# A change to a kernel

A Trainium2 kernel in raw Bass. Each change is traced through the code before it is run; then its result is given, and at the end why.

## The inputs

From the reference program:

~~~python
D_MODEL = 1024
BATCH = 1
SEQ = 128
DEPTH = 2
DEC_BATCH = 1
DEC_SEQ = 256
PAST_LEN = 128
GRID_W = 64
EPS = 1e-6
NEG_BIG = -1e30
ATTN_QBLK = 128
A_HEADS = 4
A_DIM = 32
ROPE_BASE = 10000.0
B_HEADS = 4
B_DK = 64
B_DV = 64
B_CHUNK = 32
C_HEADS = 4
C_DIM = 64
NA_WIN_H = 8
NA_WIN_W = 16
NA_QW = 16
NA_KW = NA_QW + NA_WIN_W
D_GROUPS = 4
D_GROUP_DIM = 64
A_W = A_HEADS * 2 * A_DIM
B_KW = B_HEADS * B_DK
B_VW = B_HEADS * B_DV
C_W = C_HEADS * C_DIM
D_W = D_GROUPS * D_GROUP_DIM
MIX_W = A_W + B_VW + C_W + D_W
PROJ_SPLITS = (A_W, A_W, A_W, B_KW, B_KW, B_KW, B_VW, B_VW, C_W, C_W, C_W, D_W)
PROJ_W = 3 * A_W + 3 * B_KW + 2 * B_VW + 3 * C_W + D_W
N_EXPERTS = 16
N_GROUPS = 4
TOP_K = 2
D_EXPERT = 512
kernel_name = "hybrid_dit_prefix_step"
_drawn_inputs = setup_inputs
def setup_inputs(seed: int = 0) -> dict:
    key = jax.random.key(seed)
    ks = jax.random.split(key, 26)
    f32 = jnp.float32
    nrm = lambda k, shape, s: jax.random.normal(k, shape, f32) * s
    return {
        "x_prompt": nrm(ks[0], (BATCH, SEQ, D_MODEL), 1.0),
        "x_sample": nrm(ks[1], (DEC_BATCH, DEC_SEQ, D_MODEL), 1.0),
        "cache_diff_k": nrm(ks[2], (DEC_BATCH, DEPTH, A_HEADS, PAST_LEN, 2 * A_DIM), 1.0),
        "cache_diff_v": nrm(ks[3], (DEC_BATCH, DEPTH, A_HEADS, PAST_LEN, 2 * A_DIM), 1.0),
        "cache_na_k": nrm(ks[4], (DEC_BATCH, DEPTH, C_HEADS, PAST_LEN, C_DIM), 1.0),
        "cache_na_v": nrm(ks[5], (DEC_BATCH, DEPTH, C_HEADS, PAST_LEN, C_DIM), 1.0),
        "state_hgrn": nrm(ks[6], (DEC_BATCH, DEPTH, 2, B_HEADS, B_DK, B_DV), 0.5),
        "c": nrm(ks[7], (DEC_BATCH, D_MODEL), 1.0),
        "c_ctx": nrm(ks[8], (D_MODEL,), 1.0),
        "norm1_g": 1.0 + nrm(ks[9], (DEPTH, D_MODEL), 0.05),
        "norm2_g": 1.0 + nrm(ks[10], (DEPTH, D_MODEL), 0.05),
        "ada_w": nrm(ks[11], (DEPTH, D_MODEL, 6 * D_MODEL), 0.5 * D_MODEL ** -0.5),
        "ada_b": nrm(ks[12], (DEPTH, 6 * D_MODEL), 0.02),
        "w_in": nrm(ks[13], (DEPTH, D_MODEL, PROJ_W), D_MODEL ** -0.5),
        "w_out": nrm(ks[14], (DEPTH, MIX_W, D_MODEL), MIX_W ** -0.5),
        "diff_lambda": nrm(ks[15], (DEPTH, 4, A_DIM), 0.1),
        "diff_subln_g": 1.0 + nrm(ks[16], (DEPTH, 2 * A_DIM), 0.05),
        "hgrn_lb_logits": nrm(ks[17], (DEPTH, 2, B_KW), 0.5),
        "hgrn_norm_g": 1.0 + nrm(ks[18], (DEPTH, B_DV), 0.05),
        "na_rpb": nrm(ks[19], (DEPTH, C_HEADS, 2 * NA_WIN_H - 1, 2 * NA_WIN_W - 1), 0.5),
        "router_w": nrm(ks[20], (D_MODEL, N_EXPERTS), D_MODEL ** -0.5),
        "router_b": nrm(ks[21], (N_EXPERTS,), 0.01),
        "moe_w_gate": nrm(ks[22], (DEPTH, N_EXPERTS, D_MODEL, D_EXPERT), D_MODEL ** -0.5),
        "moe_w_up": nrm(ks[23], (DEPTH, N_EXPERTS, D_MODEL, D_EXPERT), D_MODEL ** -0.5),
        "moe_w_down": nrm(ks[24], (DEPTH, N_EXPERTS, D_EXPERT, D_MODEL), D_EXPERT ** -0.5),
        "final_norm_g": 1.0 + nrm(ks[25], (D_MODEL,), 0.05),
    }
def setup_inputs(seed=0):
    import zlib
    import numpy as np
    out = dict(_drawn_inputs(seed))
    spreads = {}
    factors = {'state_hgrn': 8.0, 'hgrn_norm_g': 4.049}
    for name, (base, spread) in spreads.items():
        noise = np.random.default_rng([zlib.crc32(name.encode()), seed]).standard_normal(out[name].shape)
        drawn = base * np.exp(spread * noise) if base else spread * noise
        out[name] = __import__('jax').numpy.asarray(drawn.astype(out[name].dtype))
    for name, factor in factors.items():
        out[name] = (out[name] * factor).astype(out[name].dtype)
    return out
~~~

## The kernel

This version passes the check below. Parts that the changes do not touch are left out, as marked.

~~~python
import math
from contextlib import ExitStack
import numpy as np
import concourse.bass as bass
from concourse import mybir
F32 = mybir.dt.float32
U32 = mybir.dt.uint32
ALU = mybir.AluOpType
ACT = mybir.ActivationFunctionType
AX = mybir.AxisListType.X
P = 128
D = 1024
KC = D // P
L = 2
NT = 3
T = NT * P
H = 4
HP = 2
GRID_W = 64
EPS = 1e-6
NE = 16
FE = 512
FC = FE // P
BANKS = 8
SLOTS = 4
BLK = 4096
LEVELS = [64, 32, 16, 8, 4, 2, 1]
NLEV = len(LEVELS)
GRAM = 2 * NLEV + 1
DCOLS = 2 * NLEV * P + 4 * P + 2
TINY = 2.0 ** -60
RPB_H, RPB_W = 15, 31
RPER = 2 * GRID_W - 1
ADA_FIRST = [0, 1, 2, 3]
# ... lines 35 to 42 stand in the diff
BETWEEN = [[(l, j) for j in ADA_REST] for l in range(L)]
AHEAD = [[(l + 1, j) for j in ADA_FIRST if l + 1 < L] for l in range(L)]
PRE = [[("ada", 0, j) for j in ADA_FIRST if l == 0] + [("win", l, j) for j in WIN_ORDER[:-1]]
# ... lines 46 to 48 left out
BLOCK_NO = {blk: FIRST_BLOCK[l] + n for l in range(L) for n, blk in enumerate(PRE[l])}
MOD_ORDER = [(0, j) for j in ADA_FIRST] + [blk for l in range(L) for blk in BETWEEN[l] + AHEAD[l]]
MOD_BANK = 7
assert all(j % 4 == n % 4 for n, (_, j) in enumerate(MOD_ORDER))
assert all(len(p) % SLOTS == 0 for p in PRE) and 3 * NE % SLOTS == 0 and 3 * EXP_PER_BODY % SLOTS == 0
# ... lines 54 to 67 left out
def filler(l, at):
    kind, i = at
# ... lines 70 to 111 left out
        for job in layer_jobs(l):
# ... lines 113 to 116 left out
        for b, kind in enumerate(EJOBS):
# ... lines 118 to 120 left out
def hybrid_step(nc, x_prompt, x_sample, cache_diff_k, cache_diff_v, cache_na_k, cache_na_v, state_hgrn, ada_w, ada_b,
# ... lines 122 to 125 left out
    with ExitStack() as ctx:
        def sb(name, shape, dt=F32):
            return ctx.enter_context(nc.sbuf_tensor(name, shape, dt))
        def sem(name):
            return ctx.enter_context(nc.semaphore(name))
        ring = sb("ring", [P, SLOTS, BLK])
# ... lines 132 to 134 left out
        big = sb("big", [P, 7168])
        dbuf = sb("dbuf", [P, 2 * DCOLS])
# ... lines 137 to 153 left out
        lst = sb("lst", [P, NE, 4], U32)
        lsto = sb("lsto", [P, 4], U32)
        pay = sb("pay", [P, NT, 2, 4], U32)
        slotu = sb("slotu", [P, NT, 2], U32)
        ovt = sb("ovt", [1, 1 + 2 * MAXOV], mybir.dt.int32)
        rtmp = sb("rtmp", [P, 512])
        small = sb("small", [P, 290])
        ps = ctx.enter_context(nc.psum_tensor("ps", [P, BANKS, 512], F32))
        def carve(buf, at, *shape):
            names = "abcde"[:len(shape)]
            v = buf[:, at:at + int(np.prod(shape))]
            if len(shape) == 1:
                return v
            return v.rearrange(f"p ({' '.join(names)}) -> p {' '.join(names)}", **dict(zip(names, shape)))
        def strided(v, offset, *dims):
            return bass.AP(v.tensor, v.offset + offset, [list(v.ap[0])] + [list(d) for d in dims])
        tok = carve(big, 0, NT, PTOK)
        cqT = carve(big, NT * PTOK, HP, T)
        ckT = carve(big, NT * PTOK + HP * T, HP, 4 * P)
        xn = carve(big, 0, NT, D)
        htok = carve(big, 0, NT, D)
# ... lines 175 to 183 stand in the diff
            return v.rearrange("p (q a k) -> p q k a", q=4, k=KC)
        yr = carve(big, 0, NT, 2, D)
        junk = carve(big, 2 * NT * D, D)
# ... lines 187 to 193 left out
        Z = carve(dbuf, 0, 2, HP, T)
        E = carve(dbuf, 2 * HP * T, 2, HP, T)
        F = carve(dbuf, 4 * HP * T, 2, HP, T)
        dec = [dbuf[:, u * DCOLS:(u + 1) * DCOLS] for u in range(2)]
        prob = carve(dbuf, 0, 2, 2, T)
        wmix = carve(dbuf, 4 * T, 2, T)
        scb = carve(dbuf, 6 * T, 2, T)
        wT = carve(dbuf, 8 * T, 2, T)
# ... lines 202 to 212 stand in the diff
        nkout = carve(rtmp, 0, H, 64)
        stout = carve(gate[:, 1, :], 0, HP, 2, 64)
        o = [0]
# ... lines 216 to 219 left out
        ident = cst(P)
# ... lines 221 to 265 left out
        cnt, novv, pin, pexc, ex2 = (rtr(NE) for _ in range(5))
# ... lines 267 to 272 left out
        full = [sem(f"bank{b}_filled") for b in range(BANKS)]
        free = [sem(f"bank{b}_read_out") for b in range(BANKS)]
        landed = [sem(f"slot{s}_landed") for s in range(SLOTS)]
        d_x, d_const, d_par, d_row, d_out = (sem(n) for n in ("x_landed", "consts_landed", "params_landed", "rows_landed", "outputs_stored"))
        d_st, d_y = sem("scan_states_stored"), sem("y_stored")
        d_tabs = sem("masks_and_records_landed")
        d_skew = sem("skew_rows_written")
        d_tab, d_hrow, d_slot, d_lst = (sem(n) for n in ("table_cleared", "hidden_rows_stored", "slots_scattered", "slot_lists_landed"))
        d_yr = [sem(f"expert_rows_landed{t}") for t in range(NT)]
        d_g = [sem(f"gathered{i}") for i in range(2)]
        d_sc = [sem(f"expert_rows_stored{i}") for i in range(2)]
        s_sel, s_pay, s_ovt = (sem(n) for n in ("choices_ready", "slots_ready", "overflow_table_ready"))
        sync_passed, pool_passed = sem("sync_passed"), sem("pool_passed")
        ov = [{k: sem(f"ov{l}_{k}") for k in ("weights_landed", "tensor", "vector", "scalar", "list_landed", "gathered", "stored")} for l in range(L)]
        table = nc.dram_tensor("slot_table", (NE * T, 4), U32, kind="Internal").ap()
        hrow = nc.dram_tensor("hidden_rows", (T, D), F32, kind="Internal").ap()
        yrow = nc.dram_tensor("expert_rows", (2 * T, D), F32, kind="Internal").ap()
        skew = nc.dram_tensor("skew_rows", (L * H * RPB_H, GRID_W, RPER), F32, kind="Internal").ap()
        d_cache, d_state, d_bias, d_fin = (sem(n) for n in ("cache_landed", "state_landed", "bias_landed", "final_gain_landed"))
        ch_dve, ch_act, ch_pool = (sem(n) for n in ("vector_step", "scalar_step", "pool_step"))
        s_expc, s_sc, s_lbl, s_lbe = (sem(n) for n in ("exp_c_ready", "silu_c_ready", "init_exponents_ready", "init_exps_ready"))
        s_ss, s_ms, s_ln, s_xn = (sem(n) for n in ("sumsq_ready", "meansq_ready", "rstd_guess_ready", "xnorm_ready"))
        s_mod, s_e, s_f, s_lf = (sem(n) for n in ("modulation_ready", "exp_z_ready", "forget_ready", "log_forget_ready"))
# ... lines 296 to 302 stand in the diff
            b, nth = place[job]
            return b, nth + i
        def begin(pe, job, i=0):
            b, nth = bank(job, i)
            if place[job][1] > 1:
                pe.wait_ge(free[b], nth - 1)
            return ps[:, b, :]
        def ready(eng, job, i=0):
            b, nth = bank(job, i)
            eng.wait_ge(full[b], nth)
            return ps[:, b, :]
        def moved(eng, job, i=0):
            b, nth = bank(job, i)
            eng.wait_ge(free[b], nth)
        def release(eng, ins, job, i=0):
            b, nth = bank(job, i)
            ins.then_inc(free[b], 1)
            eng.wait_ge(free[b], nth)
# ... lines 321 to 325 left out
                last_job[("wout", l, j)] = ("wo", l, j, NT - 1)
        def block_read(sp, blk):
            if blk[0] == "ada":
# ... lines 329 to 335 stand in the diff
            for n, m in enumerate(LEVELS):
                M, nb = 2 * m, P // (2 * m)
                ref = strided(c2, m, [129, 2], [M, nb], [0, m])
# ... lines 339 to 341 left out
            at = NLEV * 2 * P
            step(eng.tensor_copy(out[:, at:at + P], c2[:, 1:129]))
            step(eng.tensor_copy(out[:, at + 3 * P:at + 4 * P], c2[:, 129:257]))
            step(eng.tensor_scalar(out[:, at + P:at + 2 * P], c2[:, 129:257], -1.0, c2[:, 257:258], ALU.mult, ALU.add))
            step(eng.tensor_scalar(out[:, at + 2 * P:at + 3 * P], c2[:, 1:129], -1.0, c2[:, 128:129], ALU.mult, ALU.add))
            eng.tensor_copy(out[:, at + 4 * P:at + 4 * P + 2], strided(c2, 128, [129, 2])).then_inc(s_diff, 1)
            eng.wait_ge(s_diff, l * len(UNITS) + u + 1)
        def gate_of(e):
            at = slice(e, e + 1) if isinstance(e, int) else bass.ds(e, 1)
            return lst[:, at, 2].bitcast(F32)
        def stored(eng, l, i, c):
            n = 16 * (NE // 2 * l + c // 2)
            if isinstance(i, int):
                if n + 16 * (EXP_PER_BODY // 2) * i > 0:
                    eng.wait_ge(d_sc[c % 2], n + 16 * (EXP_PER_BODY // 2) * i)
            else:
                eng.wait_ge(d_sc[c % 2], i * (16 * (EXP_PER_BODY // 2)) + n)
        block = ctx.enter_context(nc.Block())
        @block.sync
        def _(sp):
            sp.dma_start(par[:, :], params).then_inc(d_par, 16)
            for l in range(L):
                for i_n, (kind, m, j) in enumerate(PRE[l]):
                    n = FIRST_BLOCK[l] + i_n
# ... lines 366 to 373 stand in the diff
                    if kind == "ada":
                        g, b = j // 4, j % 4
                        sp.dma_start(ring[:, n % SLOTS, :].rearrange("p (k n) -> p k n", k=2),
                                     ada_w[m, 2 * P * b:2 * P * (b + 1), 2048 * g:2048 * (g + 1)].rearrange("(k p) n -> p k n", p=P)
                                     ).then_inc(landed[n % SLOTS], 16)
                        continue
                    src = (w_in if kind == "win" else w_out)[l, :, j * 512:(j + 1) * 512]
                    sp.dma_start(ring[:, n % SLOTS, :].rearrange("p (k n) -> p k n", k=KC),
                                 src.rearrange("(k p) n -> p k n", p=P)).then_inc(landed[n % SLOTS], 16)
# ... lines 383 to 405 stand in the diff
                n_ov = sp.value_load(ovt[0:1, 0:1], min_val=0, max_val=MAXOV)
                with sp.If(n_ov > 0):
                    with sp.Fori(0, n_ov) as r:
                        e = sp.value_load(ovt[0:1, bass.ds(r + 1, 1)], min_val=0, max_val=NE - 1)
                        for q, view in enumerate((gview, uview, dview)):
                            dst = ring[:, q, :].rearrange("p (k n) -> p k n", k=(KC, KC, FC)[q])
                            sp.dma_start(dst, view[e]).then_inc(o_["weights_landed"], 16)
                        sp.wait_ge(o_["tensor"], 4 * r + 4)
                        sp.sem_inc(sync_passed, 1)
            sp.wait_ge(s_y, 1)
            sp.dma_start(y_prompt[0], xn[:, 0, :]).then_inc(d_y, 16)
            sp.dma_start(y_sample[0].rearrange("(t p) d -> p t d", p=P), xn[:, 1:3, :]).then_inc(d_y, 16)
            sp.wait_ge(d_y, 32)
            sp.wait_ge(d_out, 16 * 4 * L)
        @block.gpsimd
        def _(pool):
            n_pool = [0]
            def step(ins):
                n_pool[0] += 1
                ins.then_inc(ch_pool, 1)
                pool.wait_ge(ch_pool, n_pool[0])
# ... lines 427 to 432 left out
            pool.wait_ge(landed[SLOTS - 1], 16)
            pool.dma_start(mk[:, :, :], masks.rearrange("p (g n) -> p g n", g=GRAM)).then_inc(d_tabs, 16)
            pool.dma_start(pay[:, :, :, :], slots0[:, 4 * NE * NT:].rearrange("p (t k w) -> p t k w", t=NT, k=2)).then_inc(d_tabs, 16)
            for l in range(L):
                if l:
                    moved(pool, ("ao", l - 1, len(ATT) - 1))
                for n, src in enumerate((cache_diff_k, cache_diff_v, cache_na_k, cache_na_v)):
                    pool.dma_start(cachek[:, n, :, :], src[0, l].rearrange("h p d -> p h d")).then_inc(d_cache, 16)
# ... lines 441 to 472 left out
                for h in range(H):
                    for qt in range(2):
                        for r2 in range(2):
                            at = ((l * H + h) * RPB_H + 7 - 2 * qt - r2) * GRID_W * RPER + GRID_W - 1
                            src = bass.AP(skew.tensor, skew.offset + at, [[RPER - 1, GRID_W], [GRID_W * RPER, 4], [1, GRID_W]])
                            pool.dma_start(bias[64 * r2:64 * r2 + 64, h, qt, :, :], src).then_inc(d_bias, 16)
# ... lines 479 to 512 left out
                pool.dma_start(table.rearrange("(p r) w -> p (r w)", p=P), slots0[:, 0:4 * NE * NT]).then_inc(d_tab, 16)
                pool.wait_ge(d_tab, 16 * (l + 1))
                pool.wait_ge(s_pay, l + 1)
                for t in range(NT):
                    for k in range(2):
# ... lines 518 to 528 stand in the diff
                    if e + 2 < NE:
                        ready(pool, ("xt1", l), e)
                        gather(e + 2)
# ... lines 532 to 538 stand in the diff
                n_ov = pool.value_load(ovt[0:1, 0:1], min_val=0, max_val=MAXOV)
                with pool.If(n_ov > 0):
# ... lines 541 to 554 stand in the diff
                for b in range(2):
                    pool.wait_ge(d_sc[b], 16 * (NE // 2) * (l + 1))
                for t in range(NT):
                    pool.dma_start(yr[:, t, :, :], yrow[2 * t * P:2 * (t + 1) * P].rearrange("(p k) d -> p k d", k=2)).then_inc(d_yr[t], 16)
# ... lines 559 to 561 left out
        @block.scalar
        def _(act):
            n_act = [0]
            def step(ins):
                n_act[0] += 1
                ins.then_inc(ch_act, 1)
                act.wait_ge(ch_act, n_act[0])
            def rstd_guess(a, b, s_in, n_in, s_done):
                act.wait_ge(s_in, n_in)
                step(act.activation(lnv[:, a:b], ms[:, a:b], ACT.Ln))
                act.activation(rs[:, a:b], lnv[:, a:b], ACT.Exp, scale=-0.5).then_inc(s_done, 1)
# ... lines 573 to 589 left out
            def rows_out(q, rows=rows):
                if q:
                    ready(act, ("mod", q - 1))
                act.wait_ge(s_rows, 4 * (q + 1))
                act.activation(rows, ps[:, MOD_BANK, :], ACT.Copy).then_inc(free[MOD_BANK], 1)
# ... lines 595 to 610 left out
            act.wait_ge(d_par, 16)
            act.activation(e1, par_c, ACT.Exp, scale=-1.0).then_inc(s_expc, 1)
            for l in range(L):
# ... lines 614 to 624 left out
                act.activation(E, Z, ACT.Exp, scale=-1.0).then_inc(s_e, 1)
# ... lines 626 to 687 left out
                for t in range(NT):
                    for h2 in range(2):
                        copy_out(oB[:, t * H + h2:(t + 1) * H:2, :], ("bo", l, t, h2),
                                 src=lambda p: p[:, 0:P].rearrange("p (a b) -> p a b", a=HP))
# ... lines 692 to 695 left out
                for i in range(len(ATT) + 3):
                    if i < len(ATT):
# ... lines 698 to 705 left out
                        else:
                            scale = 32 ** -0.5 if m == "A" else 64 ** -0.5
# ... lines 708 to 715 left out
                    if i >= 3:
# ... lines 717 to 719 left out
                        dst = (oA if m == "A" else oC)[:, t * H + h, :]
# ... lines 721 to 735 left out
                for t in range(NT):
                    copy_out(hidden_half(t, 1), ("hb", l, t, 1), src=by_row)
                for t in range(NT):
                    moved(act, ("hb", l, t, 0))
                act.dma_start(hrow.rearrange("(t p) d -> p t d", p=P), htok).then_inc(d_hrow, 16)
                act.wait_ge(s_rl, l + 1)
                act.activation(score, logit, ACT.Exp, scale=-1.0).then_inc(s_re, 1)
# ... lines 743 to 777 stand in the diff
            n_dve = [0]
            def step(ins):
                n_dve[0] += 1
                ins.then_inc(ch_dve, 1)
                dve.wait_ge(ch_dve, n_dve[0])
# ... lines 783 to 788 left out
            def normalize(n):
                dve.wait_ge(s_ss, n + 1)
                dve.tensor_scalar(ms[:, 0:NT], ss[:, 0:NT], 1.0 / D, EPS, ALU.mult, ALU.add).then_inc(s_ms, 1)
# ... lines 792 to 832 left out
            def operands(l, u):
# ... lines 834 to 842 left out
                at = NLEV * 2 * P
# ... lines 844 to 846 left out
                kk = strided(d_, at + 2 * P, [P, 2], [1, P])
                step(dve.tensor_tensor(kk, kk, strided(k0, 0, [HP * T, 2], [1, P]), ALU.mult))
                step(dve.tensor_copy(gdec[:, u, :], d_[:, at + 4 * P:at + 4 * P + 2]))
                dve.tensor_tensor(d_[:, at:at + P], k0, kT[:, 1, hp, t * P:(t + 1) * P], ALU.add).then_inc(s_X, 1)
# ... lines 851 to 883 left out
            dve.wait_ge(d_par, 16)
            dve.tensor_tensor(scp[:, :, 0:2], par_c, e1, ALU.mult).then_inc(s_sc, 1)
            dve.wait_ge(d_const, 16)
            for l in range(L):
# ... lines 888 to 952 left out
                for i in range(len(ATT) + 3):
                    if i < len(ATT):
# ... lines 955 to 968 left out
                        else:
                            nm = 2 if m == "A" else 1
                            scale = 32 ** -0.5 if m == "A" else 64 ** -0.5
# ... lines 972 to 974 left out
                            dve.tensor_scalar(nmx[:, i % 2, 0:nm], mx[:, i % 2, 0:nm], -scale, None, ALU.mult).then_inc(s_mx, 1)
# ... lines 976 to 1074 left out
                dve.tensor_copy(slotu[:, :, :], slotf).then_inc(s_pay, 1)
                if AHEAD[l]:
                    modulation(group(*AHEAD[l][-1]))
# ... lines 1078 to 1083 stand in the diff
                def over_experts(v):
                    return v.unsqueeze(1).broadcast_to([P, MAXOV, NE])
                step(dve.tensor_tensor(mat, over_experts(pexc), rb, ALU.is_le))
                step(dve.tensor_tensor(mat2, over_experts(pin), rb, ALU.is_gt))
# ... lines 1088 to 1091 left out
                step(dve.tensor_scalar(mat2, mat2, float(CAP), float(CAP), ALU.mult, ALU.add))
# ... lines 1093 to 1095 left out
                step(dve.tensor_copy(ovt[0:1, 0:1], pin[0:1, NE - 1:NE]))
                step(dve.tensor_copy(ovt[0:1, 1:1 + MAXOV], oeid[0:1, :]))
                dve.tensor_copy(ovt[0:1, 1 + MAXOV:1 + 2 * MAXOV], orow[0:1, :]).then_inc(s_ovt, 1)
# ... lines 1099 to 1123 stand in the diff
                    with dve.Fori(0, n_ov) as r:
                        def sub(ins, n):
# ... lines 1126 to 1139 stand in the diff
                for t in range(NT):
                    dve.wait_ge(d_yr[t], 16 * (l + 1))
                    y = yr[:, t, 0, :]
# ... lines 1143 to 1148 left out
            dve.tensor_tensor(xn, xn, gate[:, 0, :].unsqueeze(1).broadcast_to([P, NT, D]), ALU.mult).then_inc(s_y, 1)
        @block.tensor
        def _(pe):
            def slot(l, kind, j):
                n = BLOCK_NO[(kind, l, j)]
                pe.wait_ge(landed[n % SLOTS], 16 * (n // SLOTS + 1))
                return ring[:, n % SLOTS, :].rearrange("p (k n) -> p k n", k=KC)
            def fill(ins, job, i=0):
                ins.then_inc(full[bank(job, i)[0]], 1)
            def matmuls(out, pairs):
                for n, (a, b) in enumerate(pairs):
                    ins = pe.matmul(out, a, b, start=(n == 0), stop=(n == len(pairs) - 1))
                return ins
            def mod_rows(l, j):
# ... lines 1163 to 1170 left out
                ins.then_inc(s_rows, 1)
# ... lines 1172 to 1202 left out
            for l in range(L):
# ... lines 1204 to 1215 left out
                def b_products(u):
                    t, hp = UNITS[u]
                    d_, at = dec[u % 2], NLEV * 2 * P
# ... lines 1219 to 1224 left out
                    def grams(g):
                        halves = [(("gram", l, u, h2, g), slice(64 * h2, 64 * h2 + 64)) for h2 in range(2)]
                        banks = [begin(pe, job) for job, _ in halves]
                        for k in range(4 * g, min(4 * g + 4, GRAM)):
                            last = []
# ... lines 1230 to 1319 left out
                for hp in range(HP):
                    kc = cachek[:, 0, 2 * hp:2 * hp + 2, :].rearrange("p a b -> p (a b)")
# ... lines 1322 to 1329 left out
                for i in range(len(ATT) + 3):
# ... lines 1331 to 1344 left out
                            kw = {"tile_position": (r.start, 0)} if m == "A" else {}
                            fill(pe.matmul(p[:, 0:nk], q[r, hp, t * P:(t + 1) * P], k[r, hp, keys], start=True, stop=True, **kw), job)
                    if 0 <= i - 2 < len(ATT):
                        m, t, h = ATT[i - 2]
                        pe.wait_ge(s_w, l * len(ATT) + i - 1)
                        src = wmix[:, i % 2, :] if m == "A" else prob[:, i % 2, 0, :]
# ... lines 1351 to 1366 left out
                for c in range(6):
                    src = (oA, oB, oC)[c // 2].rearrange("p (t h) c -> p t (h c)", t=NT)
# ... lines 1369 to 1393 left out
                fill(ins, job)
# ... lines 1395 to 1397 left out
                p = begin(pe, job)
                pe.wait_ge(s_sel, l + 1)
                for t in range(NT):
                    matmuls(p[:, t * NE:(t + 1) * NE], [(ones, selm[:, b, :]) for b in range(t)] + [(tri, selm[:, t, :])])
                fill(matmuls(p[:, NT * NE:(NT + 1) * NE], [(ones, selm[:, b, :]) for b in range(NT)]), job)
# ... lines 1403 to 1449 stand in the diff
                with pe.If(n_ov > 0):
                    for b, kind in enumerate(EJOBS):
                        moved(pe, (kind, l), NE - 1)
# ... lines 1453 to 1473 stand in the diff
    def dft(n):
        ang = 2 * np.pi * (np.outer(np.arange(n), np.arange(n)) % n) / n
        return np.cos(ang), np.sin(ang)
# ... lines 1477 to 1491 left out
    kc = np.arange(GRID_W)
# ... lines 1493 to 1544 left out
~~~

## The check

Each version is built for the chip and then run in the instruction-level simulator with its race detector on. The run must end, and the outputs must be finite and agree with the reference within bounds. A version can fail by a data race, a semaphore race, a deadlock, NaN or inf, wrong values, a read of memory that it has not written, or a refusal by the build. The simulator fills memory that was never written with NaN and refuses most reads of bytes that still belong to an earlier tile. The race detector takes semaphore waits and drains, with what follows from them, as order. Queue order serves between TensorE's matmuls and transposes, except in the row-tile case below; on another engine it does not order a compute instruction's write after an earlier compute instruction's read, whatever the distance. It also counts as data races, when nothing orders them, two engines on one PSUM bank and 32-partition quadrant, reads included; two matmuls from different row tiles of one tiling mode into one bank and quadrant; and two Pool instructions in which different Q7 cores both read or both write the same 16 partitions, the cores being counted from each operand's start partition. A wait on an engine's compute instruction covers its earlier compute instructions. Most reads of SBUF or PSUM bytes last written under another tensor's name are refused, padding included.

## Change 1, to the kernel above

~~~diff
--- before.py
+++ after.py
@@ -35,8 +35,9 @@
 ADA_REST = list(range(4, 12))
 WIN_ORDER = [2, 1, 3, 0, 4, 5]
 EXP_PER_BODY = 4
-CAP = P
-MAXOV = 5
+CAP = 96
+MAXOV = 7
+QT = 32
 NOWHERE = 1 << 20
 EJOBS = ["xt0", "xt1", "zt", "a", "dn0", "dn1", "u"]
 NBODY = NE // EXP_PER_BODY
@@ -175,9 +176,8 @@
         ybuf = carve(big, NT * D, 2, D)
         sS = carve(big, NT * D + 2 * D, FE)
         zb = carve(big, NT * D + 2 * D + FE, FE)
-        zb_by_f = zb.rearrange("p (c q) -> p q c", c=FC)
-        def by_f(v):
-            return v.rearrange("p (q c) -> p q c", c=FC)
+        zb_by_f = zb.rearrange("p (q c) -> p c q", c=FC)
+        sU = carve(big, NT * D + 2 * D + 2 * FE, FE)
         def hidden_half(t, b):
             return htok[:, t, :].rearrange("p (k q a) -> p q k a", k=KC, q=KC)[:, 4 * b:4 * b + 4]
         def by_row(v):
@@ -202,11 +202,11 @@
         oB = carve(dbuf, 10 * T, NT * H, 64)
         squares = carve(mprod[:, :, :].rearrange("p a b -> p (a b)"), 0, NT * H, 64)
         xg = carve(dbuf, 0, 2, D)
-        hTg = carve(dbuf, 2 * D, KC, P)
-        zTg = carve(dbuf, 2 * D + KC * P, FC, P)
+        hTg = carve(dbuf, 2 * D, 2, KC, CAP)
+        zTg = carve(dbuf, 2 * D + 2 * KC * CAP, FC, CAP)
         mflat = mprod[:, :, :].rearrange("p a b -> p (a b)")
         diag = carve(mflat, 0, 2, 4, P)
-        rows2 = carve(dbuf, 2 * D + KC * P + FC * P, 512)
+        rows2 = carve(dbuf, 2 * D + 2 * KC * CAP + FC * CAP, 512)
         rows = gate[:, 0, 0:512]
         lamt = carve(mflat, 0, L, 4, 32)
         Ud = carve(hT[:, :, :].rearrange("p a b -> p (a b)"), 0, 2, 768)
@@ -296,7 +296,8 @@
         s_q, s_diff, s_dec, s_X, s_att = (sem(n) for n in ("q_ready", "exponents_ready", "decays_ready", "operands_ready", "b_scores_ready"))
         s_rope, s_bias, s_mx, s_pr, s_w = (sem(n) for n in ("rope_done", "bias_masked", "neg_max_ready", "c_latent_probs_ready", "weights_ready"))
         s_pss, s_pln, s_post = (sem(n) for n in ("sub_meansq_ready", "sub_rstd_guess_ready", "subnorm_ready"))
-        s_rows = sem("modulation_blocks_read")
+        s_rows, s_half, s_up = sem("modulation_blocks_read"), sem("up_halves_copied"), sem("up_halves_added")
+        s_yh = sem("result_halves_copied")
         s_diag, s_sq, s_rstd = sem("gate_diagonals_ready"), sem("head_squares_ready"), sem("head_rstd_ready")
         s_x, s_rl, s_re, s_y = (sem(n) for n in ("residual_done", "logits_ready", "router_exp_ready", "result_ready"))
         def bank(job, i=0):
@@ -329,7 +330,15 @@
                 sp.wait_ge(s_rows, MOD_ORDER.index(blk[1:]) + 1)
             else:
                 ready(sp, last_job[blk])
-        EXPERT_LAST = ["a", "u", "dn1"]
+        def queued(q):
+            if q < 2:
+                return ("a", "u")[q], 0
+            if q == 3 * NE - 1:
+                return "dn1", NE - 1
+            e, kind = divmod(q + 1, 3)
+            return ("a", "u", "dn1")[kind], e - (kind == 2)
+        def queue_place(kind, e):
+            return next(q for q in range(3 * NE) if queued(q) == (kind, e))
         def exponents(eng, step, l, u):
             t, hp = UNITS[u]
             c2, out = C2[:, hp, t, :], dec[u % 2]
@@ -366,8 +375,8 @@
                     if i_n >= SLOTS:
                         block_read(sp, PRE[l][i_n - SLOTS])
                     elif n >= SLOTS:
-                        q = 3 * NE - SLOTS + i_n
-                        ready(sp, (EXPERT_LAST[q % 3], l - 1), q // 3)
+                        kind_, e_ = queued(3 * NE - SLOTS + i_n)
+                        ready(sp, (kind_, l - 1), e_)
                     if l and i_n == 1:
                         for t in range(NT):
                             sp.wait_ge(d_yr[t], 16 * l)
@@ -383,23 +392,16 @@
                 gview = moe_w_gate[l].rearrange("e (p k) n -> e p k n", p=P)
                 uview = moe_w_up[l].rearrange("e (p k) n -> e p k n", p=P)
                 dview = moe_w_down[l].rearrange("e (p k) n -> e p k n", p=P)
-                def expert_block(e, i, q, first):
+                for q in range(3 * NE):
                     slot = (len(PRE[l]) + q) % SLOTS
-                    if first and q < SLOTS:
+                    if q < SLOTS:
                         block_read(sp, PRE[l][len(PRE[l]) - SLOTS + q])
                     else:
-                        back = q - SLOTS
-                        ready(sp, (EXPERT_LAST[back % 3], l), i * EXP_PER_BODY + back // 3)
-                        if not first:
-                            sp.wait_ge(d_par, 16)
-                    src = (gview, uview, dview)[q % 3][e]
-                    dst = ring[:, slot, :].rearrange("p (k n) -> p k n", k=(KC, KC, FC)[q % 3])
-                    sp.dma_start(dst, src).then_inc(landed[slot], 16)
-                for q in range(3 * EXP_PER_BODY):
-                    expert_block(q // 3, 0, q, True)
-                with sp.Fori(1, NBODY) as i:
-                    for q in range(3 * EXP_PER_BODY):
-                        expert_block(i * EXP_PER_BODY + q // 3, i, q, False)
+                        kind_, e_ = queued(q - SLOTS)
+                        ready(sp, (kind_, l), e_)
+                    kind_, e_ = queued(q)
+                    src, kc = {"a": (gview, KC), "u": (uview, KC), "dn1": (dview, FC)}[kind_]
+                    sp.dma_start(ring[:, slot, :].rearrange("p (k n) -> p k n", k=kc), src[e_]).then_inc(landed[slot], 16)
                 o_ = ov[l]
                 ready(sp, ("dn1", l), NE - 1)
                 sp.wait_ge(s_ovt, l + 1)
@@ -518,11 +520,11 @@
                         pool.indirect_dma_start(table, bass.IndirectOffsetOnAxis(slotu[:, t, k:k + 1], 0), pay[:, t, k, :],
                                                 None).then_inc(d_slot, 16)
                 pool.wait_ge(d_slot, 16 * 2 * NT * (l + 1))
-                pool.dma_start(lst[:, :, :], table.rearrange("(e s) w -> s e w", e=NE)[0:CAP]).then_inc(d_lst, 16)
+                pool.dma_start(lst[0:CAP, :, :], table.rearrange("(e s) w -> s e w", e=NE)[0:CAP]).then_inc(d_lst, 16)
                 pool.wait_ge(d_lst, 16 * (l + 1))
                 pool.wait_ge(d_hrow, 16 * (l + 1))
                 def gather(e):
-                    pool.indirect_dma_start(xg[:, e % 2, :], None, hrow, bass.IndirectOffsetOnAxis(lst[:, e, 0:1], 0)).then_inc(d_g[e % 2], 16)
+                    pool.indirect_dma_start(xg[0:CAP, e % 2, :], None, hrow, bass.IndirectOffsetOnAxis(lst[0:CAP, e, 0:1], 0)).then_inc(d_g[e % 2], 16)
                 gather(0)
                 gather(1)
                 for e in range(NE + 1):
@@ -532,7 +534,7 @@
                     if e:
                         moved(pool, ("dn0", l), e - 1)
                         moved(pool, ("dn1", l), e - 1)
-                        pool.indirect_dma_start(yrow, bass.IndirectOffsetOnAxis(lst[:, e - 1, 1:2], 0), ybuf[:, (e - 1) % 2, :], None,
+                        pool.indirect_dma_start(yrow, bass.IndirectOffsetOnAxis(lst[0:CAP, e - 1, 1:2], 0), ybuf[0:CAP, (e - 1) % 2, :], None,
                                                 bounds_check=2 * T - 1, oob_is_err=False).then_inc(d_sc[(e - 1) % 2], 16)
                 o_ = ov[l]
                 pool.wait_ge(s_ovt, l + 1)
@@ -541,14 +543,14 @@
                     for b in range(2):
                         pool.wait_ge(d_sc[b], 16 * (NE // 2) * (l + 1))
                     with pool.Fori(0, n_ov) as r:
-                        row = pool.value_load(ovt[0:1, bass.ds(r + (1 + MAXOV), 1)], min_val=0, max_val=(NE - 1) * T + 2 * CAP)
-                        pool.dma_start(lsto[:, :], table[bass.ds(row, CAP)]).then_inc(o_["list_landed"], 16)
+                        row = pool.value_load(ovt[0:1, bass.ds(r + (1 + MAXOV), 1)], min_val=0, max_val=(NE - 1) * T + 3 * CAP)
+                        pool.dma_start(lsto[0:CAP, :], table[bass.ds(row, CAP)]).then_inc(o_["list_landed"], 16)
                         pool.wait_ge(o_["list_landed"], 16 * r + 16)
                         pool.sem_inc(pool_passed, 1)
-                        pool.indirect_dma_start(xg[:, 0, :], None, hrow, bass.IndirectOffsetOnAxis(lsto[:, 0:1], 0)).then_inc(o_["gathered"], 16)
+                        pool.indirect_dma_start(xg[0:CAP, 0, :], None, hrow, bass.IndirectOffsetOnAxis(lsto[0:CAP, 0:1], 0)).then_inc(o_["gathered"], 16)
                         pool.wait_ge(o_["vector"], 4 * r + 4)
                         pool.sem_inc(pool_passed, 1)
-                        pool.indirect_dma_start(yrow, bass.IndirectOffsetOnAxis(lsto[:, 1:2], 0), ybuf[:, 0, :], None,
+                        pool.indirect_dma_start(yrow, bass.IndirectOffsetOnAxis(lsto[0:CAP, 1:2], 0), ybuf[0:CAP, 0, :], None,
                                                 bounds_check=2 * T - 1, oob_is_err=False).then_inc(o_["stored"], 16)
                         pool.wait_ge(o_["stored"], 16 * r + 16)
                         pool.sem_inc(pool_passed, 1)
@@ -743,35 +745,46 @@
                 if AHEAD[l]:
                     rows_out(group(*AHEAD[l][-1]), rows2)
                 act.wait_ge(d_lst, 16 * (l + 1))
-                def copy(dst, job, e):
-                    p = ready(act, job, e)
-                    release(act, act.activation(dst, p, ACT.Copy), job, e)
-                def expert(i, es, first=False, last=False):
+                def turned_out(e, at):
+                    p = ready(act, ("xt1", l), e)
+                    release(act, act.activation(hTg[:, at, 4:8, :].rearrange("p a b -> p (a b)"), p[:, 0:4 * CAP], ACT.Copy), ("xt1", l), e)
+                def expert(i, es, first=False, last=False, next_=True):
                     e = i * EXP_PER_BODY + es
                     if not last:
-                        copy(hTg[:, 4:8, :].rearrange("p a b -> p (a b)"), ("xt1", l), e)
+                        p = ready(act, ("a", l), e)
+                        if not first:
+                            moved(act, ("u", l), e - 1)
+                        act.activation(sS[0:CAP], p[0:CAP], ACT.Silu)
+                        release(act, act.activation(sU[2 * QT:CAP], p[CAP:P], ACT.Copy), ("a", l), e)
                     if not first:
-                        copy(zTg.rearrange("p a b -> p (a b)"), ("zt", l), e - 1)
+                        p = ready(act, ("zt", l), e - 1)
+                        release(act, act.activation(zTg.rearrange("p a b -> p (a b)"), p[:, 0:FC * CAP], ACT.Copy), ("zt", l), e - 1)
+                    if next_:
+                        turned_out(e + 1, (es + 1) % 2)
                     if not last:
-                        p = ready(act, ("a", l), e)
-                        release(act, act.activation(sS, p, ACT.Silu), ("a", l), e)
+                        p = ready(act, ("u", l), e)
+                        act.activation(sU[0:2 * QT], p[2 * QT:P], ACT.Copy).then_inc(s_half, 1)
                     if not first:
                         p = ready(act, ("dn0", l), e - 1)
                         stored(act, l, i, es - 1)
-                        release(act, act.activation(ybuf[:, (es - 1) % 2, 0:512], p, ACT.Copy, scale=gate_of(e - 1)), ("dn0", l), e - 1)
+                        act.activation(ybuf[0:CAP, (es - 1) % 2, 0:512], p[0:CAP], ACT.Copy)
+                        release(act, act.activation(ybuf[2 * QT:CAP, (es - 1) % 2, 512:1024], p[CAP:P], ACT.Copy), ("dn0", l), e - 1)
+                turned_out(0, 0)
                 for e in range(EXP_PER_BODY):
                     expert(0, e, first=(e == 0))
-                with act.Fori(1, NBODY) as i:
+                with act.Fori(1, NBODY - 1) as i:
                     for e in range(EXP_PER_BODY):
                         expert(i, e)
-                expert(NBODY, 0, last=True)
+                for e in range(EXP_PER_BODY):
+                    expert(NBODY - 1, e, next_=(e < EXP_PER_BODY - 1))
+                expert(NBODY, 0, last=True, next_=False)
                 o_ = ov[l]
                 act.wait_ge(s_ovt, l + 1)
                 n_ov = act.value_load(ovt[0:1, 0:1], min_val=0, max_val=MAXOV)
                 with act.If(n_ov > 0):
                     with act.Fori(0, n_ov) as r:
                         act.wait_ge(o_["tensor"], 4 * r + 2)
-                        act.activation(sS, ps[:, 2, :], ACT.Silu).then_inc(o_["scalar"], 1)
+                        act.activation(sS[0:CAP], ps[0:CAP, 2, :], ACT.Silu).then_inc(o_["scalar"], 1)
             sum_squares(2 * L)
         @block.vector
         def _(dve):
@@ -1078,6 +1091,8 @@
                 step(dve.tensor_scalar(novv, cnt, float(CAP), None, ALU.is_gt))
                 step(dve.tensor_scalar(ex2, cnt, float(2 * CAP), None, ALU.is_gt))
                 step(dve.tensor_tensor(novv, novv, ex2, ALU.add))
+                step(dve.tensor_scalar(ex2, cnt, float(3 * CAP), None, ALU.is_gt))
+                step(dve.tensor_tensor(novv, novv, ex2, ALU.add))
                 step(dve.tensor_tensor_scan(pin, ones[:, 0:NE], novv, 0.0, ALU.mult, ALU.add))
                 step(dve.tensor_tensor(pexc, pin, novv, ALU.subtract))
                 rb = ridx.unsqueeze(2).broadcast_to([P, MAXOV, NE])
@@ -1099,25 +1114,37 @@
                 dve.wait_ge(s_ovt, l + 1)
                 dve.wait_ge(s_pay, l + 1)
                 dve.wait_ge(d_lst, 16 * (l + 1))
-                def expert(i, es, first=False, last=False):
+                def turned_out(e, at):
+                    p = ready(dve, ("xt0", l), e)
+                    release(dve, dve.tensor_copy(hTg[:, at, 0:4, :].rearrange("p a b -> p (a b)"), p[:, 0:4 * CAP]), ("xt0", l), e)
+                def expert(i, es, first=False, last=False, next_=True):
                     e = i * EXP_PER_BODY + es
+                    if next_:
+                        turned_out(e + 1, (es + 1) % 2)
                     if not last:
-                        p = ready(dve, ("xt0", l), e)
-                        release(dve, dve.tensor_copy(hTg[:, 0:4, :].rearrange("p a b -> p (a b)"), p), ("xt0", l), e)
+                        p = ready(dve, ("u", l), e)
+                        dve.wait_ge(s_half, i * EXP_PER_BODY + NE * l + es + 1)
+                        dve.tensor_tensor(sU[0:2 * QT], sU[0:2 * QT], p[0:2 * QT], ALU.add).then_inc(s_up, 1)
+                        dve.wait_ge(s_up, i * EXP_PER_BODY + NE * l + es + 1)
+                        moved(dve, ("a", l), e)
+                        release(dve, dve.scalar_tensor_tensor(out=zb[0:CAP], in0=sS[0:CAP], scalar=gate_of(e)[0:CAP], in1=sU[0:CAP],
+                                                              op0=ALU.mult, op1=ALU.mult), ("u", l), e)
                     if not first:
                         p = ready(dve, ("dn1", l), e - 1)
                         stored(dve, l, i, es - 1)
-                        release(dve, dve.tensor_scalar(ybuf[:, (es - 1) % 2, 512:1024], p, gate_of(e - 1), None, ALU.mult), ("dn1", l), e - 1)
-                    if not last:
-                        p = ready(dve, ("u", l), e)
-                        moved(dve, ("a", l), e)
-                        release(dve, dve.tensor_tensor(zb_by_f, by_f(sS), by_f(p), ALU.mult), ("u", l), e)
+                        half = ybuf[0:2 * QT, (es - 1) % 2, 512:1024]
+                        dve.tensor_copy(half, p[2 * QT:P]).then_inc(s_yh, 1)
+                        dve.wait_ge(s_yh, i * EXP_PER_BODY + NE * l + es)
+                        release(dve, dve.tensor_tensor(half, half, p[0:2 * QT], ALU.add), ("dn1", l), e - 1)
+                turned_out(0, 0)
                 for e in range(EXP_PER_BODY):
                     expert(0, e, first=(e == 0))
-                with dve.Fori(1, NBODY) as i:
+                with dve.Fori(1, NBODY - 1) as i:
                     for e in range(EXP_PER_BODY):
                         expert(i, e)
-                expert(NBODY, 0, last=True)
+                for e in range(EXP_PER_BODY):
+                    expert(NBODY - 1, e, next_=(e < EXP_PER_BODY - 1))
+                expert(NBODY, 0, last=True, next_=False)
                 o_ = ov[l]
                 n_ov = dve.value_load(ovt[0:1, 0:1], min_val=0, max_val=MAXOV)
                 with dve.If(n_ov > 0):
@@ -1126,14 +1153,15 @@
                             ins.then_inc(o_["vector"], 1)
                             dve.wait_ge(o_["vector"], 4 * r + n)
                         dve.wait_ge(o_["tensor"], 4 * r + 1)
-                        sub(dve.tensor_copy(hTg, ps[:, 0:2, :].rearrange("p a (b c) -> p (a b) c", c=P)), 1)
+                        sub(dve.tensor_copy(hTg[:, 0, :, :].rearrange("p (a b) c -> p a (b c)", a=2), ps[:, 0:2, 0:4 * CAP]), 1)
                         dve.wait_ge(o_["tensor"], 4 * r + 2)
                         dve.wait_ge(o_["scalar"], r + 1)
-                        sub(dve.tensor_tensor(zb_by_f, by_f(sS), by_f(ps[:, 3, :]), ALU.mult), 2)
+                        sub(dve.scalar_tensor_tensor(out=zb[0:CAP], in0=sS[0:CAP], scalar=lsto[0:CAP, 2:3].bitcast(F32), in1=ps[0:CAP, 3, :],
+                                                     op0=ALU.mult, op1=ALU.mult), 2)
                         dve.wait_ge(o_["tensor"], 4 * r + 3)
-                        sub(dve.tensor_copy(zTg.rearrange("p a b -> p (a b)"), ps[:, 4, :]), 3)
+                        sub(dve.tensor_copy(zTg.rearrange("p a b -> p (a b)"), ps[:, 4, 0:FC * CAP]), 3)
                         dve.wait_ge(o_["tensor"], 4 * r + 4)
-                        sub(dve.tensor_scalar(ybuf[:, 0, :], ps[:, 5:7, :].rearrange("p a b -> p (a b)"), lsto[:, 2:3].bitcast(F32), None, ALU.mult), 4)
+                        sub(dve.tensor_copy(ybuf[0:CAP, 0, :], ps[0:CAP, 5:7, :].rearrange("p a b -> p (a b)")), 4)
                 for s in range(2):
                     for b in range(2):
                         moved(dve, ("gbc", l, 1, s, b))
@@ -1403,47 +1431,75 @@
                 if AHEAD[l]:
                     mod_turn(group(*AHEAD[l][-1]), rows2)
                 n0 = FIRST_BLOCK[l] + len(PRE[l])
-                def expert(i, es, first=False, last=False):
+                def turn(kind, e, srcs):
+                    p = begin(pe, (kind, l), e)
+                    for n, s in enumerate(srcs):
+                        ins = pe.transpose(p[:, n * CAP:(n + 1) * CAP], s, ident[0:CAP, 0:CAP])
+                    fill(ins, (kind, l), e)
+                def turn_rows(i, es):
+                    pe.wait_ge(d_g[es % 2], i * (16 * EXP_PER_BODY // 2) + 16 * (NE // 2 * l + es // 2 + 1))
+                    for b in range(2):
+                        turn(f"xt{b}", i * EXP_PER_BODY + es, [xg[0:CAP, es % 2, k * P:(k + 1) * P] for k in range(4 * b, 4 * b + 4)])
+                def quarter(p, g, a, w, start, stop):
+                    return pe.matmul(p[QT * g:QT * (g + 1), :], a, w, start=start, stop=stop, tile_position=(0, QT * g))
+                def expert(i, es, first=False, last=False, next_=True):
                     e = i * EXP_PER_BODY + es
-                    def block_of(c, q):
-                        n = n0 + 3 * c + q
-                        pe.wait_ge(landed[n % SLOTS], i * (16 * 3 * EXP_PER_BODY // SLOTS) + 16 * (n // SLOTS + 1))
-                        return ring[:, n % SLOTS, :].rearrange("p (k n) -> p k n", k=(KC, KC, FC)[q])
-                    def turn(kind, e_, srcs):
-                        p = begin(pe, (kind, l), e_)
-                        for n, s in enumerate(srcs):
-                            ins = pe.transpose(p[:, n * P:(n + 1) * P], s, ident)
-                        fill(ins, (kind, l), e_)
+                    def block(kind, back, kc):
+                        if first or last:
+                            n = n0 + queue_place(kind, e - back)
+                            pe.wait_ge(landed[n % SLOTS], 16 * (n // SLOTS + 1))
+                        else:
+                            n = n0 + 3 * es + {"a": -1, "u": 0, "dn1": 1}[kind]
+                            pe.wait_ge(landed[n % SLOTS], i * (16 * 3 * EXP_PER_BODY // SLOTS) + 16 * (n // SLOTS + 1))
+                        return ring[:, n % SLOTS, :].rearrange("p (k n) -> p k n", k=kc)
                     if not last:
-                        half = i * (16 * EXP_PER_BODY // 2) + 16 * (NE // 2 * l + es // 2 + 1)
-                        pe.wait_ge(d_g[es % 2], half)
                         for b in range(2):
-                            turn(f"xt{b}", e, [xg[:, es % 2, k * P:(k + 1) * P] for k in range(4 * b, 4 * b + 4)])
+                            moved(pe, (f"xt{b}", l), e)
+                        h = hTg[:, es % 2, :, :]
+                        wg = block("a", 0, KC)
+                        wu = block("u", 0, KC)
+                        p = begin(pe, ("a", l), e)
+                        for k in range(KC):
+                            for g in range(4):
+                                third = min(g, 2)
+                                ins = quarter(p, g, h[:, k, QT * third:QT * (third + 1)], (wg if g < 3 else wu)[:, k, :], k == 0, k == KC - 1)
+                        fill(ins, ("a", l), e)
                     if not first:
                         moved(pe, ("u", l), e - 1)
-                        turn("zt", e - 1, [zb[:, f * P:(f + 1) * P] for f in range(FC)])
+                        turn("zt", e - 1, [zb_by_f[0:CAP, f, :] for f in range(FC)])
+                    if next_:
+                        turn_rows(i, es + 1)
                     if not last:
-                        w = block_of(es, 0)
-                        p = begin(pe, ("a", l), e)
-                        for b in range(2):
-                            moved(pe, (f"xt{b}", l), e)
-                        fill(matmuls(p, [(hTg[:, k, :], w[:, k, :]) for k in range(KC)]), ("a", l), e)
+                        p = begin(pe, ("u", l), e)
+                        for k in range(KC // 2):
+                            for g in range(4):
+                                third, kk = g % 2, k + (KC // 2) * (g // 2)
+                                ins = quarter(p, g, h[:, kk, QT * third:QT * (third + 1)], wu[:, kk, :], k == 0, k == KC // 2 - 1)
+                        fill(ins, ("u", l), e)
                     if not first:
-                        w = block_of(es - 1, 2)
+                        w = block("dn1", 1, FC)
                         moved(pe, ("zt", l), e - 1)
-                        for b in range(2):
-                            p = begin(pe, (f"dn{b}", l), e - 1)
-                            fill(matmuls(p, [(zTg[:, f, :], w[:, f, b * 512:(b + 1) * 512]) for f in range(FC)]), (f"dn{b}", l), e - 1)
-                    if not last:
-                        w = block_of(es, 1)
-                        p = begin(pe, ("u", l), e)
-                        fill(matmuls(p, [(hTg[:, k, :], w[:, k, :]) for k in range(KC)]), ("u", l), e)
+                        p = begin(pe, ("dn0", l), e - 1)
+                        for f in range(FC):
+                            for g in range(4):
+                                third, b = min(g, 2), g // 3
+                                ins = quarter(p, g, zTg[:, f, QT * third:QT * (third + 1)], w[:, f, b * 512:(b + 1) * 512], f == 0, f == FC - 1)
+                        fill(ins, ("dn0", l), e - 1)
+                        p = begin(pe, ("dn1", l), e - 1)
+                        for f in range(FC // 2):
+                            for g in range(4):
+                                third, ff = g % 2, f + (FC // 2) * (g // 2)
+                                ins = quarter(p, g, zTg[:, ff, QT * third:QT * (third + 1)], w[:, ff, 512:1024], f == 0, f == FC // 2 - 1)
+                        fill(ins, ("dn1", l), e - 1)
+                turn_rows(0, 0)
                 for e in range(EXP_PER_BODY):
                     expert(0, e, first=(e == 0))
-                with pe.Fori(1, NBODY) as i:
+                with pe.Fori(1, NBODY - 1) as i:
                     for e in range(EXP_PER_BODY):
                         expert(i, e)
-                expert(NBODY, 0, last=True)
+                for e in range(EXP_PER_BODY):
+                    expert(NBODY - 1, e, next_=(e < EXP_PER_BODY - 1))
+                expert(NBODY, 0, last=True, next_=False)
                 o_ = ov[l]
                 pe.wait_ge(s_ovt, l + 1)
                 n_ov = pe.value_load(ovt[0:1, 0:1], min_val=0, max_val=MAXOV)
@@ -1453,21 +1509,21 @@
                     with pe.Fori(0, n_ov) as r:
                         pe.wait_ge(o_["gathered"], 16 * r + 16)
                         for k in range(KC):
-                            ins = pe.transpose(ps[:, k // 4, (k % 4) * P:(k % 4 + 1) * P], xg[:, 0, k * P:(k + 1) * P], ident)
+                            ins = pe.transpose(ps[:, k // 4, (k % 4) * CAP:(k % 4 + 1) * CAP], xg[0:CAP, 0, k * P:(k + 1) * P], ident[0:CAP, 0:CAP])
                         ins.then_inc(o_["tensor"], 1)
                         pe.wait_ge(o_["vector"], 4 * r + 1)
                         pe.wait_ge(o_["weights_landed"], 48 * r + 48)
                         wg, wu = (ring[:, q, :].rearrange("p (k n) -> p k n", k=KC) for q in range(2))
                         wd = ring[:, 2, :].rearrange("p (k n) -> p k n", k=FC)
-                        matmuls(ps[:, 2, :], [(hTg[:, k, :], wg[:, k, :]) for k in range(KC)])
-                        matmuls(ps[:, 3, :], [(hTg[:, k, :], wu[:, k, :]) for k in range(KC)]).then_inc(o_["tensor"], 1)
+                        matmuls(ps[0:CAP, 2, :], [(hTg[:, 0, k, :], wg[:, k, :]) for k in range(KC)])
+                        matmuls(ps[0:CAP, 3, :], [(hTg[:, 0, k, :], wu[:, k, :]) for k in range(KC)]).then_inc(o_["tensor"], 1)
                         pe.wait_ge(o_["vector"], 4 * r + 2)
                         for f in range(FC):
-                            ins = pe.transpose(ps[:, 4, f * P:(f + 1) * P], zb[:, f * P:(f + 1) * P], ident)
+                            ins = pe.transpose(ps[:, 4, f * CAP:(f + 1) * CAP], zb_by_f[0:CAP, f, :], ident[0:CAP, 0:CAP])
                         ins.then_inc(o_["tensor"], 1)
                         pe.wait_ge(o_["vector"], 4 * r + 3)
                         for b in range(2):
-                            ins = matmuls(ps[:, 5 + b, :], [(zTg[:, f, :], wd[:, f, b * 512:(b + 1) * 512]) for f in range(FC)])
+                            ins = matmuls(ps[0:CAP, 5 + b, :], [(zTg[:, f, :], wd[:, f, b * 512:(b + 1) * 512]) for f in range(FC)])
                         ins.then_inc(o_["tensor"], 1)
                         pe.wait_ge(o_["vector"], 4 * r + 4)
 def constants():
~~~

### Trace

1. Hunks in order.
- Constants: CAP 128→96, MAXOV 5→7, QT=32.
- Views: `zb_by_f` becomes a strided read view; `sU` is new, in `big`.
- `hTg` is doubled to [P,2,8,96], `zTg` is [P,4,96], `rows2` moves (dbuf).
- Semaphores `s_half`, `s_up`, `s_yh` are new.
- SP: `queued` and `queue_place` reorder the weight blocks; the loop over 48 blocks is unrolled.
- Pool: `lst`, `xg`, `ybuf`, `lsto` are cut to 96 partitions, and the row bound is 3*CAP.
- ACT, DVE, PE: expert pipelines are rewritten with 32-column quarters and a peeled last body.
- DVE: a third overflow threshold is added.
- Overflow path: sizes are cut to CAP, and the gate moves before the down product.

2. Space. `sU` starts at 3072+2048+1024 = 6144 and ends at 6656 of 7168. `junk` starts at 6144 too, so they share bytes. `yr` ends at 6144. In dbuf, hTg is 2048..3584, zTg 3584..3968, rows2 3968..4480. DCOLS = 1792+512+2 = 2306, so dbuf holds 4612. All fit, and rows2 touches neither hTg nor zTg.

3. Does `junk` collide with `sU`? Its name and `sum_squares` suggest ACT's discarded squares, though the writing lines are left out. The norm ahead of the experts passes `s_ss` to DVE and back before ACT reaches `wait_ge(d_lst, ...)`. The next norm needs the residual, which DVE builds after its last `sU` read. Both views are of tensor `big`, so no other tensor's name is involved.

4. Weight queue. `queued`: q0=a0, q1=u0, q2=a1, q3=u1, q4=dn0 (kind "dn1", expert 0), q5=a2, …, q44=a15, q45=u15, q46=dn14, q47=dn15. In general a(e)=3e-1, u(e)=3e, dn(e-1)=3e+1. PE uses them in that order. The loop form in `block` is n0+3es+{-1,0,1} plus 48 per body: 12 blocks over 4 slots are 3 landings of 16 each.
For i=1, es=0, "a": n=n0-1, slot 3, wait 16*(n0/4)+48. Block q=11 is the third landing of slot 3 after n0, value 16*(n0/4+3). Equal. For e=16, `queue_place("dn1",15)`=47. For e=0 the places are 0 and 1.

5. Refill of a slot: q waits for `full` of queued(q-4). `wu` is read in job "a" and again in job "u", but its slot waits on "u", the later. `w` of the down product is read by dn0 then dn1, and the wait is "dn1". The next layer's first four use queued(44..47). The removed `d_par` wait after the first body ordered nothing that PE's `full` waits do not order.

6. Arithmetic of quarters. Bank a: g=0..2 hold gate rows 0..95; g=3 holds up rows 64..95 in partitions 96..127. Bank u: g=0,1 are rows 0..63 over k=0..3, g=2,3 the same rows over k=4..7. ACT copies p[96:128] to sU[64:96] and p[64:128] to sU[0:64]; DVE adds p[0:64]. Up is therefore complete for 96 rows. dn0 holds columns 0..511 of all rows plus columns 512..1023 of rows 64..95; dn1 splits f=0,1 and f=2,3 for rows 0..63. ybuf is covered fully.
`zb_by_f[:, f, :]` takes columns 4q+f, and `dview` puts row 4p+k at chunk k, so the contraction agrees. The gate multiplies z, which commutes with the down product.

7. Do four interleaved accumulation groups in one bank clear one another? Each has start at its own first k, but writes one quadrant only. The Trainium skill's PSUM page gives the zero region as bank × written quadrants and calls groups in different quadrants independent. All have row tile 0, so the row-tile hazard is absent.

8. Operands. ACT and DVE partition starts are 0, 64, 96 with 32, 64 or 96 partitions. `scalar_tensor_tensor` reads sS, sU and gate all from partition 0. The additions take one SBUF and one PSUM input. Transposes have 96 rows and `ident[0:CAP, 0:CAP]`; four outputs take 384 of 512 columns.

9. Bank u has two readers. ACT reads p[64:128] and increments `s_half`; DVE waits `i * EXP_PER_BODY + NE * l + es + 1` before reading p[0:64]. Release is on DVE's final product, which follows both reads. Bank a: ACT's second activation carries the release and covers the first. Each job still gives one `free` per expert.

10. Values of the new semaphores. e=0, l=0: s_half 1, s_up 1. e=5 (i=1, es=1): 6. e=15: 16; layer 1 begins at 17. `s_yh` for e-1: at e=1 value 1, at the last call (i=4, es=0) 16. Each has a single incrementer.

11. Hazards on reuse.
- hTg: `turned_out(e + 1, ...)` overwrites the buffer of e-1. It waits for xt(e+1), which PE issues after a(e), hence after u(e-1).
- zb: DVE writes z(e) after `ready` u(e), which PE issues after zt(e-1).
- sS and sU: ACT waits `moved(act, ("u", l), e - 1)`. At e=0 of layer 1, the zt(15) chain of layer 0 covers it.
- zTg: ACT rewrites it after zt(e-1), which follows dn1(e-2) on PE.
- ybuf: both halves wait `stored`; at c=-1 the count is 2i-1 scatters of the odd buffer, which is right. Pool waits dn0 and dn1, and so sees ACT's and DVE's parts.

12. Can the loop lock up? In trip e, PE issues a(e), zt(e-1), xt(e+1), u(e), dn(e-1). ACT goes a(e), zt(e-1), xt1(e+1), u half, dn0(e-1). DVE goes xt0(e+1), u(e), dn1(e-1). DVE's u(e) needs ACT's a(e) and half, both earlier in ACT's trip. PE's zt(e-1) needs u(e-1), from the previous trip. Pool's gather(e+1) needs xt1(e-1) and, earlier, dn(e-3). The order is acyclic. At e=15 `next_` is false everywhere; e=16 does zt, dn only.

13. Gather wait: `turn_rows(i, 4)` at i=1 needs 32+16*3=80, the fifth even gather, expert 8. Correct.

14. Overflow. With 768 picks, seven experts at 97 use 679; the remaining 89 cannot buy another 96. Three thresholds suffice since 4*96=384=T. Highest row end: 15*384+288+96 = 6144, the table's length. ex2 is reused only after `step` waits. Whether the scratch behind `mat` and `mat2`, grown from 80 to 112 columns each, fits is decided by left-out lines; the printed ones show no failure.

15. Overflow sizes: hTg[:,0] as [P,2,384] from ps[:,0:2,0:384] agrees. `lsto[0:CAP, 2:3]` is landed before the gather and reaches DVE through PE. lst partitions 96..127 are no longer written, and every printed read stops at CAP.

16. Weighing: no ordering or value fault was found. The riskiest new access is DVE's read of `sU` behind ACT's copy into it, closed by the `s_half` wait. What remains open is the unseen scratch allocation for MAXOV=7 and the builder's view of `tile_position=(0, QT * g)`. The forecast is that the version passes.

Verdict before the run: it passes the check (chance of passing: 77 in 100).

### Result

The version passed the check. It also gave the right result on a Trainium2 chip.

## Why change 1 passed

A near version failed with a data race:

~~~text
RaceCondition: Single-core race (core 0)
READ(big) without proper synchronization with prior op WRITE(big) which is DVE instruction #698, but this READ is only synchronized with DVE instructions through #697.
Prior Instruction I-4647 : DVE TensorCopy wait:S[bank6_filled]>=R[DVE_tmp_4644] out=[dt.float32@big_set+6144:[[7168, 64], [1, 512]]] in=[dt.float32@ps_set+3072:[[4096, 64], [1, 512]]]  update:S[vector_step]++1
Current Instruction I-4649 : DVE TensorTensor wait:S[vector_step]>=484 out=[dt.float32@big_set+6144:[[7168, 64], [1, 512]]] in=[dt.float32@big_set+6144:[[7168, 64], [1, 512]], dt.float32@ps_set+265216:[[4096, 64], [1, 512]]] op=AluOpType.add  update:S[vector_step]++1
~~~

From that version to this one:

~~~diff
--- before.py
+++ after.py
@@ -297,5 +297,6 @@
         s_rope, s_bias, s_mx, s_pr, s_w = (sem(n) for n in ("rope_done", "bias_masked", "neg_max_ready", "c_latent_probs_ready", "weights_ready"))
         s_pss, s_pln, s_post = (sem(n) for n in ("sub_meansq_ready", "sub_rstd_guess_ready", "subnorm_ready"))
-        s_rows = sem("modulation_blocks_read")
+        s_rows, s_half, s_up = sem("modulation_blocks_read"), sem("up_halves_copied"), sem("up_halves_added")
+        s_yh = sem("result_halves_copied")
         s_diag, s_sq, s_rstd = sem("gate_diagonals_ready"), sem("head_squares_ready"), sem("head_rstd_ready")
         s_x, s_rl, s_re, s_y = (sem(n) for n in ("residual_done", "logits_ready", "router_exp_ready", "result_ready"))
@@ -761,4 +762,7 @@
                     if next_:
                         turned_out(e + 1, (es + 1) % 2)
+                    if not last:
+                        p = ready(act, ("u", l), e)
+                        act.activation(sU[0:2 * QT], p[2 * QT:P], ACT.Copy).then_inc(s_half, 1)
                     if not first:
                         p = ready(act, ("dn0", l), e - 1)
@@ -1120,6 +1124,7 @@
                     if not last:
                         p = ready(dve, ("u", l), e)
-                        step(dve.tensor_copy(sU[0:2 * QT], p[0:2 * QT]))
-                        step(dve.tensor_tensor(sU[0:2 * QT], sU[0:2 * QT], p[2 * QT:P], ALU.add))
+                        dve.wait_ge(s_half, i * EXP_PER_BODY + NE * l + es + 1)
+                        dve.tensor_tensor(sU[0:2 * QT], sU[0:2 * QT], p[0:2 * QT], ALU.add).then_inc(s_up, 1)
+                        dve.wait_ge(s_up, i * EXP_PER_BODY + NE * l + es + 1)
                         moved(dve, ("a", l), e)
                         release(dve, dve.scalar_tensor_tensor(out=zb[0:CAP], in0=sS[0:CAP], scalar=gate_of(e)[0:CAP], in1=sU[0:CAP],
@@ -1129,6 +1134,7 @@
                         stored(dve, l, i, es - 1)
                         half = ybuf[0:2 * QT, (es - 1) % 2, 512:1024]
-                        step(dve.tensor_copy(half, p[0:2 * QT]))
-                        release(dve, dve.tensor_tensor(half, half, p[2 * QT:P], ALU.add), ("dn1", l), e - 1)
+                        dve.tensor_copy(half, p[2 * QT:P]).then_inc(s_yh, 1)
+                        dve.wait_ge(s_yh, i * EXP_PER_BODY + NE * l + es)
+                        release(dve, dve.tensor_tensor(half, half, p[0:2 * QT], ALU.add), ("dn1", l), e - 1)
                 turned_out(0, 0)
                 for e in range(EXP_PER_BODY):
~~~

The easiest place to break is DVE's read of bytes it has just written, inside `with dve.Fori(1, NBODY - 1) as i`. The kernel's `step` counts `n_dve` in Python, so one copy of the loop body holds one fixed wait value, while `vector_step` keeps rising on every trip.

The near version used `step` there. Its message shows this: the copy waits on a register, `R[DVE_tmp_4644]`, so it is in the loop, but the add waits on the constant `S[vector_step]>=484`. Big offset 6144 is `sU`, and ps offsets 3072 and 265216 are partitions 0 and 64 of bank 6. The pair is therefore `step(dve.tensor_copy(sU[0:2 * QT], p[0:2 * QT]))` and the add after it. Once the count has passed 484, likely on the second trip, the wait orders nothing.

The Trainium skill's VectorE page says that the DRAIN after each op does not make a same-engine read-after-write safe; for the check such a pair needs a wait or an explicit drain. The near version on a chip: not run.

The passing version waits on counts that contain `i`. `s_half` orders ACT's copy, `s_up` orders the add before `scalar_tensor_tensor`, and `s_yh` orders the `half` pair. At i=2, es=0, l=0 the values are 9, 9 and 8, each the newest increment.

The trace in hindsight. The forecast was right. Step 10 decided it: it evaluated the waits inside the loop (e=5 gives 6; `s_yh` runs from 1 to 16), which are the counts the near version lacked. It did not say that DVE's own read-after-write is what `s_up` and `s_yh` protect, nor that `step` cannot serve inside `Fori`. Step 16 put the main risk on `s_half` alone.

Step 8's list of partition counts leaves out the 128-partition copies into `hTg` and `zTg`, which start at partition 0. Step 14's overflow bound tries only seven experts at 97; the cheapest case, 289+289+97=675, leaves 93, still under 96, so MAXOV=7 holds.

Step 3 (`junk`), step 4 (n0 a multiple of 4) and step 14 (scratch) rested on left-out lines. The result settles the scratch space and `tile_position` doubts for this build.

To carry over. When a dependent pair on one VectorE queue is placed inside a `Fori` body, check that the wait value between the two contains the loop index; a counter kept in Python gives a constant that later trips have already passed.
